# A change to a kernel

A Trainium2 kernel in Tile for eight cores. Each change is traced through the code before it is run; then its result is given, and at the end why.

## The inputs

From the reference program:

~~~python
D_MODEL = 1024
BATCH = 1
SEQ = 512
DEPTH = 2
N_BRANCH = 4
BRANCH_W = D_MODEL // 2
N_GROUPS = 4
GROUP_W = BRANCH_W // N_GROUPS
POOL_WINDOWS = (2, 4, 8, 16)
CONV_K = 31
SHORT_K = 3
CHUNK = 128
N_PIECES = 12
N_BRANCH_COLS = N_PIECES * BRANCH_W
IN_COLS = N_BRANCH_COLS + N_BRANCH * D_MODEL
RMS_EPS = 1e-6
LN_EPS = 1e-5
kernel_name = "hybrid_gated_parallel_mixers"
_first_inputs = setup_float32
_narrow_inputs = setup_float32
~~~

The reference program's inputs, by name, type and shape, before any split over the cores:

~~~text
x: bfloat16 [1, 512, 1024]
norm_g: bfloat16 [2, 1024]
w_in: bfloat16 [2, 1024, 10240]
pool_w: bfloat16 [2, 4, 128, 128]
pool_scale: bfloat16 [2, 512]
conv_w: bfloat16 [2, 31, 512]
conv_b: bfloat16 [2, 512]
conv_ln_g: bfloat16 [2, 512]
conv_ln_b: bfloat16 [2, 512]
sgu_ln_g: bfloat16 [2, 512]
sgu_ln_b: bfloat16 [2, 512]
sgu_w: bfloat16 [2, 4, 128, 128]
sgu_b: bfloat16 [2, 4, 128]
sc_w: bfloat16 [2, 3, 512]
w_branch: bfloat16 [2, 4, 512, 1024]
w_o: bfloat16 [2, 1024, 1024]
final_g: bfloat16 [1024]
~~~

## The kernel

This version passes the check below.

~~~python
import contextlib
import ml_dtypes
import numpy as np
import concourse.bass as bass
from concourse import mybir
BF = mybir.dt.bfloat16
F32 = mybir.dt.float32
I32 = mybir.dt.int32
ALU = mybir.AluOpType
ACTF = mybir.ActivationFunctionType
C8 = ("core_a", "core_b", "hbm")
G4 = ("core_a", "core_b")
GROUPS = [list(range(8))]
WINDOWS = (2, 4, 8, 16)
DEPTH, KT, H, NR, TJ = 2, 8, 256, 8, 32
RS = -0.3125
def input_shard_spec():
    return {
        "pool_w": (None, G4, None, "hbm"),
        "pool_scale": (None, C8),
        "conv_w": (None, None, C8),
        "conv_b": (None, C8),
        "conv_ln_g": (None, C8),
        "conv_ln_b": (None, C8),
        "sgu_ln_g": (None, C8),
        "sgu_ln_b": (None, C8),
        "sgu_w": (None, G4, None, None),
        "sgu_b": (None, G4, None),
        "sc_w": (None, None, C8),
    }
def pool_tables():
    s = np.arange(128)[:, None]
    t = np.arange(128)[None, :]
    out = np.zeros((4, 128, 384), np.float32)
    for g, win in enumerate(WINDOWS):
        d = t - s
        band = ((d >= 0) & (d < win)).astype(np.float32)
        eye = (d == 0).astype(np.float32)
        out[g, :, 0:128] = band / np.minimum(t + 1, win) - eye
        out[g, :, 128:256] = band / win - eye
        d2 = t + 128 - s
        out[g, :, 256:384] = ((d2 >= 0) & (d2 < win)).astype(np.float32) / win
    return out.astype(ml_dtypes.bfloat16)
def kernel(tc, ins, outs):
    nc = tc.nc
    V, S, P, PE, SY = nc.vector, nc.scalar, nc.gpsimd, nc.tensor, nc.sync
    dep = mybir.DependencyInfo(mybir.DependencyClass.Sync, mybir.DependencyReason.DATA)
    ptab = nc.inline_tensor(pool_tables(), name="pooltab")
    eye_np = np.concatenate([np.eye(128), np.tile(np.eye(64), (2, 1)), np.tile(np.eye(32), (4, 4)), np.triu(np.ones((128, 128)))], 1)
    etab = nc.inline_tensor(eye_np.astype(ml_dtypes.bfloat16), name="eyetab")
    with contextlib.ExitStack() as st:
        cst = st.enter_context(tc.sbuf_pool(name="cst", bufs=1))
        wp = st.enter_context(tc.sbuf_pool(name="wts", bufs=1))
        wk = st.enter_context(tc.sbuf_pool(name="wk", bufs=2))
        pp = st.enter_context(tc.psum_pool(name="pp", bufs=2))
        X = [cst.tile([128, 2, 1024], BF, name=f"X{hf}") for hf in range(2)]
        def xload(eng, hf, tt):
            eng.dma_start(out=X[hf][:, tt, :], in_=ins["x"][0, hf * H + tt * 128:hf * H + (tt + 1) * 128, :])
        for tt, eng in ((0, SY), (1, S)):
            for h in range(2):
                eng.dma_start(out=X[0][:, tt, h * 512:(h + 1) * 512], in_=ins["x"][0, tt * 128:(tt + 1) * 128, h * 512:(h + 1) * 512])
        eyes = cst.tile([128, 448], BF, name="eyes")
        S.dma_start(out=eyes[:, 0:192], in_=etab[:, 0:192])
        eye, eye2, tri = eyes[:, 0:128], eyes[:, 128:192], eyes[:, 320:448]
        pid = SY.partition_id()
        grp = pid // 2
        side = pid % 2
        warm = cst.tile([128, 1], F32, name="warm")
        V.memset(warm[:], 0.0)
        S.activation(warm[:], warm[:], ACTF.Sqrt)
        epsr = cst.tile([128, 1], F32, name="epsr")
        V.memset(epsr[:], RS * RS * 1e-6)
        ngr = cst.tile([16, 128], BF, name="ngr")
        S.dma_start(out=ngr[:], in_=ins["norm_g"].rearrange("l (e p) -> (l e) p", p=128))
        PS = cst.tile([20, DEPTH, 128], BF, name="PS")
        V.memset(PS[:], 0.0)
        P.dma_start(out=PS[16:17, :, 0:64], in_=ins["conv_ln_g"].rearrange("(o l) c -> o l c", o=1))
        P.dma_start(out=PS[16:17, :, 64:128], in_=ins["sgu_ln_g"].rearrange("(o l) c -> o l c", o=1))
        P.dma_start(out=PS[17:18, :, 0:64], in_=ins["conv_ln_b"].rearrange("(o l) c -> o l c", o=1))
        P.dma_start(out=PS[17:18, :, 64:128], in_=ins["pool_scale"].rearrange("(o l) c -> o l c", o=1))
        fgN = cst.tile([128, 256], BF, name="fgN")
        blk = cst.tile([128, 128], F32, name="blk")
        epsc = cst.tile([128, 1], F32, name="epsc")
        V.memset(epsc[:], 0.25e-6)
        wrm = cst.tile([128, 256], BF, name="wrm")
        V.memset(wrm[:], 0.0)
        one1 = cst.tile([1, 64], BF, name="one1")
        V.memset(one1[:], 1.0)
        wdma = []
        gate = []
        depth = [3]
        def wload(out, in_):
            i = SY.dma_start(out=out, in_=in_)
            while gate:
                tc.add_manual_dep(i.ins, gate.pop().name, dep, reason="behind this send")
            if len(wdma) >= depth[0]:
                tc.add_manual_dep(i.ins, wdma[-depth[0]].ins.name, dep, reason="pace")
            wdma.append(i)
        W = [{} for _ in range(DEPTH)]
        ptile = cst.tile([128, 384], BF, name="ptile")
        xo = cst.tile([128, 2, 256], BF, name="xo")
        def piece(l, i):
            return ins["w_in"][l, :, i * 512:(i + 1) * 512].rearrange("(k p) c -> p k c", p=128)[:, :, bass.ds(pid * 64, 64)]
        PAIRS = {1: (3, 10), 0: (2, 9), 2: (4, 7), 3: (11, 1), 4: (8, 5)}
        def load_T(l, T):
            W[l][T] = wp.tile([128, KT, 128], BF, name=f"w{l}_{T}")
            for hi in range(2):
                wload(W[l][T][:, :, hi * 64:(hi + 1) * 64], piece(l, PAIRS[T][hi]))
        def load_tm(l):
            W[l]["tm"] = wp.tile([128, KT, 192], BF, name=f"wtm{l}")
            wload(W[l]["tm"][:, :, 0:64], piece(l, 6))
            wload(W[l]["tm"][:, :, 64:192], ins["w_in"][l, :, 0:512].rearrange("(k p) c -> p k c", p=128)[:, :, bass.ds(grp * 128, 128)])
        def branch(q):
            return side * 2 + 1 if q == 0 else (1 - side) * 2
        def load_rest(l):
            w = W[l]
            w["g"] = [wp.tile([128, KT, 256], BF, name=f"wg{l}_{q}") for q in range(2)]
            w["b"] = wp.tile([128, NR, 256], BF, name=f"wb{l}")
            for q in range(2):
                for h in range(2):
                    wload(w["g"][q][:, h * 4:(h + 1) * 4, :],
                          ins["w_in"][l, h * 512:(h + 1) * 512, 6144:10240].rearrange("(k p) c -> p k c", p=128)
                          [:, :, bass.ds(branch(q) * 1024 + grp * 256, 256)])
            for q in range(2):
                wload(w["b"][q * 64:(q + 1) * 64, :, :],
                      ins["w_branch"][l].rearrange("n (r p) d -> p (n r) d", p=64)
                      [:, bass.ds(branch(q) * NR, NR), bass.ds(grp * 256, 256)])
        def load_o(l):
            w = W[l]
            w["o"] = wp.tile([128, KT, 1024], BF, name=f"wo{l}")
            for q in range(KT):
                wload(w["o"][:, q, :], ins["w_o"][l, q * 128:(q + 1) * 128, :])
            if l == 0:
                for g in range(4):
                    SY.dma_start(out=xo[g * TJ:(g + 1) * TJ, :, :],
                                 in_=ins["x"][0].rearrange("(h q) d -> q h d", h=2)[bass.ds(pid * TJ, TJ), :, g * 256:(g + 1) * 256])
        load_T(0, 1)
        SY.dma_start(out=PS[0:16, :, 0:64], in_=ins["conv_w"][:, 0:31:2, :].rearrange("l k c -> k l c"))
        SY.dma_start(out=PS[1:16, :, 64:128], in_=ins["conv_w"][:, 1:31:2, :].rearrange("l k c -> k l c"))
        for row, lo, k in ((18, 64, 0), (18, 0, 1), (19, 64, 2)):
            P.dma_start(out=PS[row:row + 1, :, lo:lo + 64], in_=ins["sc_w"][:, k:k + 1, :].rearrange("l k c -> k l c"))
        load_T(0, 0)
        load_T(0, 2)
        xload(SY, 1, 0)
        xload(SY, 1, 1)
        cbt = cst.tile([128, DEPTH, 64], BF, name="cbt")
        SY.dma_start(out=cbt[:], in_=ins["conv_b"].rearrange("(o l) c -> o l c", o=1).to_broadcast([128, DEPTH, 64]))
        load_T(0, 3)
        load_tm(0)
        SY.dma_start(out=ptile[:], in_=ptab[bass.ds(grp, 1), :, :].rearrange("o s t -> (o s) t"))
        load_T(0, 4)
        pwt = cst.tile([128, DEPTH, 64], BF, name="pwt")
        SY.dma_start(out=pwt[:], in_=ins["pool_w"][:, 0].rearrange("l c d -> c l d"))
        SY.dma_start(out=eyes[:, 192:448], in_=etab[:, 192:448])
        bbt = cst.tile([128, DEPTH, 64], BF, name="bbt")
        SY.dma_start(out=bbt[:], in_=ins["sgu_ln_b"].rearrange("(o l) c -> o l c", o=1).to_broadcast([128, DEPTH, 64]))
        wst = cst.tile([128, DEPTH, 128], BF, name="wst")
        SY.dma_start(out=wst[:], in_=ins["sgu_w"][:, 0].rearrange("l t s -> t l s"))
        sbt = cst.tile([1, DEPTH, 128], BF, name="sbt")
        SY.dma_start(out=sbt[:], in_=ins["sgu_b"].rearrange("l o t -> o l t"))
        fgB = cst.tile([128, 256], BF, name="fgB")
        for g in range(4):
            SY.dma_start(out=fgB[g * TJ:(g + 1) * TJ, :], in_=ins["final_g"][g * 256:(g + 1) * 256].rearrange("(o c) -> o c", o=1).to_broadcast([TJ, 256]))
        load_rest(0)
        load_o(0)
        def rsqrt(x, shape, tag, out):
            y0 = wk.tile(shape, F32, name=f"nr_y{tag}")
            a = wk.tile(shape, F32, name=f"nr_a{tag}")
            b = wk.tile(shape, F32, name=f"nr_b{tag}")
            q = wk.tile(shape, F32, name=f"nr_q{tag}")
            V.tensor_scalar(y0[:].bitcast(I32), x.bitcast(I32), -0.5, float(0x5F3759DF), ALU.mult, ALU.add)
            yield
            V.tensor_tensor(a[:], y0[:], y0[:], ALU.mult)
            yield
            V.tensor_tensor(b[:], a[:], x, ALU.mult)
            yield
            V.scalar_tensor_tensor(q[:], b[:], -4.2, b[:], ALU.add, ALU.mult)
            yield
            V.scalar_tensor_tensor(a[:], q[:], 7.0, b[:], ALU.add, ALU.mult)
            yield
            V.scalar_tensor_tensor(out, a[:], -7.0, y0[:], ALU.add, ALU.mult)
            yield
        dests, order = {}, []
        nosync = mybir.DependencyInfo(mybir.DependencyClass.NoSync, mybir.DependencyReason.DATA)
        def open_cc(key, dst):
            dests[key] = dst
        def send(key, src, **pat):
            dst = dests[key]
            with tc.collective(replica_groups=GROUPS, shared_outs=[dst], sems=1, stream=key[0]) as cc:
                inc = cc.remote_dma_broadcast_einops(dst, src, remote_sem=cc.sems[0], **pat)
                cc.wait_inc(cc.sems[0], inc, acquire=[dst])
            trig = cc.last_trigger.ins
            if order:
                tc.add_manual_dep(trig, order[-1].name, nosync, reason="send order")
            order.append(trig)
        def interleave(*gens):
            gens = list(gens)
            while gens:
                for g in list(gens):
                    try:
                        next(g)
                    except StopIteration:
                        gens.remove(g)
        def ahead(n, g):
            for _ in range(n):
                next(g)
            return g
        def run(gen):
            for _ in gen:
                pass
        HT = {}
        XR = [cst.tile([128, 256], F32, name=f"xr{hf}") for hf in range(2)]
        ngS = cst.tile([128, 16], F32, name="ngS")
        prm = [{} for _ in range(DEPTH)]
        def normT():
            pn = pp.tile([128, 16], BF, tag="tm", bufs=1, name="pn")
            PE.transpose(pn[:], ngr[:], eye[0:16, 0:16])
            V.tensor_scalar(ngS[:], pn[:], RS, None, ALU.mult)
        fn = {}
        def warm_up(n):
            pw = pp.tile([128, 512], F32, tag="bo", bufs=2, name="pw")
            for _ in range(n):
                PE.matmul(pw[:, 0:256], wrm[:, 0:128], wrm[:], start=True, stop=True)
        def first_sq(hf, tt):
            if tt == 0:
                fn[hf] = wk.tile([128, 2], F32, name="ms0")
            junk = wk.tile([128, 1024], BF, name="junk")
            S.activation(junk[:], X[hf][:, tt, :], ACTF.Square, scale=1.0 / 32.0, accum_out=fn[hf][:, tt:tt + 1])
        def first_norm(hf):
            fn[hf] = ms = wk.tile([128, 2], F32, name="ms0")
            for tt in range(2):
                ab = [wk.tile([128, 1], F32, name=f"ab{q}") for q in range(2)]
                ja = wk.tile([128, 512], BF, name="ja")
                S.activation(ja[:], X[hf][:, tt, 0:512], ACTF.Square, scale=1.0 / 32.0, accum_out=ab[0][:])
                jb = wk.tile([128, 512], BF, name="jb")
                half = X[hf][:, tt, 512:1024]
                V.scalar_tensor_tensor(jb[:], half, 1.0 / 1024.0, half, ALU.mult, ALU.mult, accum_out=ab[1][:])
                V.tensor_tensor(ms[:, tt:tt + 1], ab[0][:], ab[1][:], ALU.add)
        def first_scale(hf):
            ms = fn[hf]
            r0 = wk.tile([128, 2], F32, name="r0")
            dg = wk.tile([128, 2, 128], BF, name="dg")
            if hf == 0:
                sq = wk.tile([128, 2], F32, name="sq0")
                for tt in range(2):
                    S.activation(sq[:, tt:tt + 1], ms[:, tt:tt + 1], ACTF.Sqrt, scale=RS * RS, bias=epsr[:])
                    V.reciprocal(r0[:, tt:tt + 1], sq[:, tt:tt + 1])
                    V.tensor_scalar(dg[:, tt, :], eye, r0[:, tt:tt + 1], -1.0, ALU.mult, ALU.mult)
                S.activation(warm[:], warm[:], ACTF.Silu)
            else:
                me = wk.tile([128, 2], F32, name="me0")
                V.tensor_scalar(me[:], ms[:], 1e-6, None, ALU.add)
                run(rsqrt(me[:], [128, 2], "i", r0[:]))
                for tt in range(2):
                    V.tensor_scalar(dg[:, tt, :], eye, r0[:, tt:tt + 1], None, ALU.mult)
            fn[hf] = dg
        def first_T(hf):
            dg = fn[hf]
            HT[0, hf] = wk.tile([128, KT, NR, TJ], BF, name=f"hT{hf}")
            hv = HT[0, hf][:].rearrange("p e r j -> p e (r j)")
            pts = [pp.tile([128, 2, 256], F32, tag="bo" if q % 2 else "zz", bufs=2, name="pt") for q in range(4)]
            for tt in range(2):
                for q in range(4):
                    for e in range(2):
                        PE.matmul(pts[q][:, e, tt * 128:(tt + 1) * 128], X[hf][:, tt, (2 * q + e) * 128:(2 * q + e + 1) * 128], dg[:, tt, :],
                                  start=True, stop=True)
            for q in range(4):
                for e in range(2):
                    g = ngS[:, 2 * q + e:2 * q + e + 1]
                    if q % 2 == 0:
                        V.tensor_scalar(hv[:, 2 * q + e, :], pts[q][:, e, :], g, None, ALU.mult)
                    else:
                        S.activation(hv[:, 2 * q + e, :], pts[q][:, e, :], ACTF.Copy, scale=g)
        def derive_conv(l):
            d = prm[l]
            pv = pp.tile([128, 20], BF, tag="zz", bufs=2, name="pv")
            PE.transpose(pv[:], PS[:, l, :], eye[0:20, 0:20])
            d["vf"] = cst.tile([128, 3], F32, name=f"vf{l}")
            V.memset(d["vf"][0:64, 2:3], 1.0)
            V.tensor_copy(d["vf"][64:128, 2:3], pv[64:128, 17:18])
            V.tensor_scalar(d["vf"][:, 0:1], pv[:, 16:17], RS, None, ALU.mult)
            V.tensor_copy(d["vf"][:, 1:2], pv[:, 17:18])
            cw = cst.tile([128, 18], BF, name=f"cw{l}")
            V.tensor_scalar(cw[:, 0:16], pv[:, 0:16], 0.5, None, ALU.mult)
            V.tensor_copy(cw[:, 16:18], pv[:, 18:20])
            d["D"] = cst.tile([128, 18, 64], BF, name=f"D{l}")
            for eng, lo, hi in ((P, 0, 6), (V, 6, 18)) if l == 0 else ((V, 0, 18),):
                eng.tensor_tensor(d["D"][:, lo:hi, :], cw[:, lo:hi].unsqueeze(2).to_broadcast([128, hi - lo, 64]),
                                  eye2.unsqueeze(1).to_broadcast([128, hi - lo, 64]), ALU.mult)
            d["cb"] = cbt[:, l, :]
            d["pw"] = pwt[:, l, :]
        def derive_sgu(l):
            d = prm[l]
            pw_ = pp.tile([128, 128], BF, tag="zz", bufs=2, name="pw_")
            PE.transpose(pw_[:], wst[:, l, :], eye)
            d["wsT"] = cst.tile([128, 128], BF, name=f"wsT{l}")
            V.tensor_tensor(d["wsT"][:], pw_[:], tri, ALU.mult)
        def derive_R(l):
            d = prm[l]
            pr = pp.tile([128, 128], F32, tag="zz", bufs=2, name="pr")
            PE.matmul(pr[64:128, :], bbt[:, l, :], d["wsT"][:], start=True, stop=False)
            PE.matmul(pr[64:128, :], one1[:], sbt[:, l, :], start=False, stop=True)
            d["R"] = cst.tile([128, 128], F32, name=f"R{l}")
            V.tensor_copy(d["R"][64:128, :], pr[64:128, :])
        state = {}
        def proj(l, hf, out, wt):
            hT = HT[l, hf]
            for k in range(KT):
                PE.matmul(out.rearrange("p (r j) -> p r j", j=TJ), wt[:, k, :], hT[:, k, :, :], start=(k == 0), stop=(k == KT - 1))
        def T_tile(name):
            return pp.tile([128, 512], F32, tag="T", bufs=3, name=name)
        def zz(shape, name, dt=F32):
            return pp.tile(shape, dt, tag="zz", bufs=2, name=name)
        def open_a(l, hf):
            s = state[l, hf] = {}
            s["YV"] = wk.tile([128, 2, 2, 64], F32, name="YV")
            s["bs"] = wk.tile([128, 4, 6], F32, name="bs")
            s["bg"] = wk.tile([128, NR, 4, 6], F32, name=f"bg{hf}")
            open_cc(("c1", l, hf), s["bg"][:].rearrange("p r a b -> p r (a b)"))
            s["ZG"] = wk.tile([128, NR, H], BF, name="ZG")
            open_cc(("c2", l, hf), s["ZG"][:])
            s["ZS"] = wk.tile([128, 4, 2, H], BF, name="ZS")
        def open_b(l, hf):
            s = state[l, hf]
            s["MR"] = wk.tile([128, NR, 2, TJ], BF, name="MR")
            open_cc(("c4", l, hf), s["MR"][:])
            if l + 1 < DEPTH:
                HT[l + 1, hf] = wk.tile([128, KT, NR, TJ], BF, name=f"hT{hf}")
                open_cc(("c5", l, hf), HT[l + 1, hf][:])
            else:
                s["og"] = wk.tile([128, NR, 256], BF, name="og")
                for g in range(4):
                    open_cc((f"c6{g}", l, hf), s["og"][g * TJ:(g + 1) * TJ])
        def a1(l, hf, hook=None):
            a1_mm(l, hf, hook)
            a1_out(l, hf)
        def a1_mm(l, hf, hook=None):
            s, w = state[l, hf], W[l]
            if (l, hf) == (0, 0):
                p1 = s["p1"] = T_tile("p1")[:, 0:256]
            else:
                p1 = s["p1"] = pp.tile([128, 256], F32, tag="bo", bufs=2, name="p1")
            p01 = pp.tile([128, 512], F32, tag="tm", bufs=1, name="p01") if (l, hf) == (0, 1) else T_tile("p01")
            proj(l, hf, p1[:], w[1])
            if hook:
                hook()
            proj(l, hf, p01[:, 0:256], w[0])
            s["p01"] = p01
        def a1_out(l, hf):
            s = state[l, hf]
            p01 = s["p01"]
            sg = wk.tile([128, H], BF, name="sg")
            S.activation(sg[0:64, :], s["p1"][0:64, :], ACTF.Tanh, scale=0.5)
            S.activation(sg[64:128, :], s["p1"][64:128, :], ACTF.Copy)
            Y = s["Y"] = wk.tile([128, 288], BF, name=f"Y{hf}")
            CX = s["CX"] = wk.tile([128, H + 2], BF, name=f"CX{hf}")
            if hf == 0:
                V.memset(Y[0:64, 0:30], 0.0)
                V.memset(CX[64:128, 0:2], 0.0)
            else:
                V.tensor_copy(Y[0:64, 0:30], state[l, 0]["Y"][0:64, 256:286])
                V.tensor_copy(CX[64:128, 0:2], state[l, 0]["CX"][64:128, 256:258])
            V.memset(Y[64:128, 0:1], 0.0)
            V.scalar_tensor_tensor(Y[0:64, 30:286], sg[0:64, :], 1.0, p01[0:64, 0:256], ALU.add, ALU.mult)
            V.tensor_tensor(CX[64:128, 2:258], sg[64:128, :], p01[64:128, 0:256], ALU.mult)
            V.tensor_copy(Y[64:128, 1:287], Y[0:64, 0:286])
            V.tensor_copy(CX[0:64, 0:H], CX[64:128, 1:H + 1])
        def a_tm(l, hf):
            s, w = state[l, hf], W[l]
            hT = HT[l, hf]
            ptm = pp.tile([128, 2, 192], F32, tag="tm", bufs=1, name="ptm")
            for tt in range(2):
                for k in range(KT):
                    PE.matmul(ptm[:, tt, :], hT[:, k, 4 * tt:4 * tt + 4, :], w["tm"][:, k, :], start=(k == 0), stop=(k == KT - 1))
            YV, bs = s["YV"], s["bs"]
            S.activation(YV[:, :, 1, :], ptm[:, :, 0:64], ACTF.Copy)
            px = s["px"] = wk.tile([128, 2, 128], BF, name=f"px{hf}")
            S.activation(px[:], ptm[:, :, 64:192], ACTF.Copy)
            for i in (1, 3):
                V.bn_stats(bs[:, i, :], YV[:, i // 2, i % 2, :])
        def a_conv(l, hf):
            s, d = state[l, hf], prm[l]
            Y, YV, bs = s["Y"], s["YV"], s["bs"]
            pcv = pp.tile([128, 2, 64], F32, tag="bo", bufs=2, name="pcv")
            for tt in range(2):
                for j in range(16):
                    PE.matmul(pcv[:, tt, :], Y[:, 2 * j + tt * 128:2 * j + tt * 128 + 128], d["D"][:, j, :], start=(j == 0), stop=(j == 15))
            V.tensor_tensor(YV[:, :, 0, :], pcv[:], d["cb"].unsqueeze(1).to_broadcast([128, 2, 64]), ALU.add)
            for i in (0, 2):
                V.bn_stats(bs[:, i, :], YV[:, i // 2, i % 2, :])
        def a_c1(l, hf):
            send(("c1", l, hf), state[l, hf]["bs"][:].rearrange("p a b -> p (a b)"), repeat="R p f -> S p R f")
        def a_T2(l, hf):
            s, w = state[l, hf], W[l]
            s["p23"] = T_tile("p23")
            proj(l, hf, s["p23"][:, 0:256], w[2])
        def a_T3(l, hf):
            s, w = state[l, hf], W[l]
            proj(l, hf, s["p23"][:, 256:512], w[3])
            gt = s["gt"] = wk.tile([128, 512], BF, name="gt")
            S.activation(gt[:], s["p23"][:], ACTF.Silu)
        def a_pool(l, hf):
            s, px = state[l, hf], state[l, hf]["px"]
            ppl = zz([128, H], "ppl")
            for tt in range(2):
                first = hf == 0 and tt == 0
                o = ppl[:, tt * 128:(tt + 1) * 128]
                PE.matmul(o, px[:, tt, :], ptile[:, 0:128] if first else ptile[:, 128:256], start=True, stop=first)
                if not first:
                    prev = px[:, 0, :] if tt else state[l, 0]["px"][:, 1, :]
                    PE.matmul(o[:, 0:16], prev, ptile[:, 256:272], start=False, stop=True)
            pl = s["pl"] = wk.tile([128, H], BF, name="pl")
            S.activation(pl[:], ppl[:], ACTF.Copy)
        def a_T4(l, hf, hook=None):
            s, w, d = state[l, hf], W[l], prm[l]
            CX = s["CX"]
            s["p4"] = T_tile("p4")
            proj(l, hf, s["p4"][:, 0:256], w[4])
            if hook:
                hook()
            a_pool(l, hf)
            pz1 = s["pz1"] = zz([128, H], "pz1")
            PE.matmul(pz1[0:64, :], d["D"][:, 16, :], CX[:, 0:H], start=True, stop=False)
            PE.matmul(pz1[0:64, :], d["D"][64:128, 17, :], CX[64:128, 2:2 + H], start=False, stop=True)
            PE.matmul(pz1[64:128, :], d["pw"], s["pl"][:], start=True, stop=True)
        def g_ug(l, hf):
            s = state[l, hf]
            gt, p4 = s["gt"], s["p4"]
            V.tensor_tensor(gt[0:64, 256:512], gt[0:64, 256:512], p4[0:64, 0:256], ALU.mult)
            yield
            V.tensor_tensor(gt[64:128, 0:256], gt[64:128, 0:256], p4[64:128, 0:256], ALU.mult)
            yield
        def g_Z1(l, hf):
            s, d = state[l, hf], prm[l]
            Z1 = s["Z1"] = wk.tile([128, H], BF, name="Z1")
            V.scalar_tensor_tensor(Z1[:], s["pz1"][:], d["vf"][:, 2:3], s["gt"][:, 256:512], ALU.mult, ALU.mult)
            yield
        def z1_copy(l, hf):
            s = state[l, hf]
            S.activation(s["ZS"][:, :, 1, :], s["Z1"][:].unsqueeze(1).to_broadcast([128, 4, H]), ACTF.Copy)
        def a_gate(l, hf, i, h):
            s, w = state[l, hf], W[l]
            if i == 0 and h == 0:
                s["tg"] = wk.tile([128, 2, 512], BF, name="tg")
            if h == 0:
                s["pg"] = T_tile("pg")
            proj(l, hf, s["pg"][:, h * 256:(h + 1) * 256], w["g"][h][:, :, (1 - i) * 128:(2 - i) * 128])
            if h == 1:
                S.activation(s["tg"][:, i, :], s["pg"][:], ACTF.Tanh, scale=0.5)
        def g_ln(l, hf):
            s = state[l, hf]
            bg, YV = s["bg"], s["YV"]
            mv = wk.tile([128, 4, 2], F32, name="mv")
            for i in range(4):
                V.bn_aggr(mv[:, i, :], bg[:, :, i, :])
            yield
            ve = wk.tile([128, 4], F32, name="ve")
            V.tensor_scalar(ve[:], mv[:, :, 1], 1e-5, None, ALU.add)
            yield
            rs = wk.tile([128, 4], F32, name="rsl")
            yield from rsqrt(ve[:], [128, 4], "l", rs[:])
            s["yv"] = wk.tile([128, 2, 2, 64], BF, name="yv")
            nb = wk.tile([128, 4], F32, name="nb")
            V.scalar_tensor_tensor(nb[:], mv[:, :, 0], -1.0, rs[:], ALU.mult, ALU.mult)
            s["ln"] = mv, rs, nb
            yield
        def ln_out(l, hf):
            s = state[l, hf]
            YV = s["YV"]
            mv, rs, nb = s["ln"]
            yv = s["yv"]
            for i in (0, 2):
                S.activation(yv[:, i // 2, i % 2, :], YV[:, i // 2, i % 2, :], ACTF.Identity, scale=rs[:, i:i + 1], bias=nb[:, i:i + 1])
            for i in (1, 3):
                V.tensor_scalar(yv[:, i // 2, i % 2, :], YV[:, i // 2, i % 2, :], mv[:, i, 0:1], rs[:, i:i + 1], ALU.subtract, ALU.mult)
        def a_z0(l, hf):
            s, d = state[l, hf], prm[l]
            yv = s["yv"]
            pz0 = zz([128, H], "pz0")
            for tt in range(2):
                PE.matmul(pz0[64:128, tt * 128:(tt + 1) * 128], yv[:, tt, 1, :], d["wsT"][:], start=True, stop=True)
                PE.matmul(pz0[0:64, tt * 128:(tt + 1) * 128], yv[:, tt, 0, :], eye, start=True, stop=True)
            cs = s["cs"] = wk.tile([128, H], BF, name="cs")
            s["pz0"] = pz0
            S.activation(cs[0:64, :], pz0[0:64, :], ACTF.Silu, scale=d["vf"][0:64, 0:1], bias=d["vf"][0:64, 1:2])
        def z0_out(l, hf):
            z0_dve(l, hf)
            z0_send(l, hf)
        def z0_dve(l, hf):
            s, d = state[l, hf], prm[l]
            gt, cs, pz0 = s["gt"], s["cs"], s["pz0"]
            Z0 = wk.tile([128, H], BF, name="Z0")
            V.scalar_tensor_tensor(cs[64:128, :].rearrange("p (a t) -> p a t", a=2), pz0[64:128, :].rearrange("p (a t) -> p a t", a=2),
                                   d["vf"][64:128, 0:1], d["R"][64:128, :].unsqueeze(1).to_broadcast([64, 2, 128]), ALU.mult, ALU.add)
            V.tensor_tensor(Z0[:], cs[:], gt[:, 0:256], ALU.mult)
            s["Z0"] = Z0
        def z0_send(l, hf):
            s = state[l, hf]
            Z0 = s["Z0"]
            V.tensor_copy(s["ZS"][:, :, 0, :], Z0[:].unsqueeze(1).to_broadcast([128, 4, H]))
            send(("c2", l, hf), s["ZS"][:].rearrange("p c s f -> p (c s) f"), rearrange="R p S f -> S p R f")
        def b_last_mm():
            s, w = state[1, 1], W[1]
            zg = s["ZG"]
            s["bl"] = []
            for t in range(2):
                ps = [zz([128, 128], "bl") if t == 0 else T_tile("bl") for _ in range(2)]
                s["bl"].append(ps)
                for r in range(NR):
                    for q in range(2):
                        rows = slice(q * 64, (q + 1) * 64)
                        PE.matmul(ps[q][:, 0:128], w["b"][rows, r, 0:128], zg[rows, r, t * 128:(t + 1) * 128], start=(r == 0), stop=(r == NR - 1))
        def b_last_merge():
            s = state[1, 1]
            for t in range(2):
                m = [wk.tile([128, 128], BF, name=f"ml{q}") for q in range(2)]
                for q in range(2):
                    V.scalar_tensor_tensor(m[q][:], s["tg"][:, 1, q * H + t * 128:q * H + (t + 1) * 128], 1.0, s["bl"][t][q][:, 0:128], ALU.add, ALU.mult)
                V.tensor_tensor(s["mg"][:, 4 * t:4 * t + 4, 0, :], m[0][:].rearrange("p (s j) -> p s j", j=TJ),
                                m[1][:].rearrange("p (s j) -> p s j", j=TJ), ALU.add)
            send(("c4", 1, 1), s["mg"][:], rearrange="R p S t j -> S p R t j")
        def b_res():
            s = state[1, 1]
            s["xh"] = wk.tile([128, 256], BF, name="xh")
            s["xl"] = wk.tile([128, 256], BF, name="xl")
            V.tensor_scalar(s["xh"][:], XR[1][:], 2.0, None, ALU.mult)
            V.scalar_tensor_tensor(s["xl"][:], XR[1][:], 2.0, s["xh"][:], ALU.mult, ALU.subtract)
        def b_res_mm():
            s = state[1, 1]
            s["pl_"] = T_tile("pxl")
            for n, q in enumerate(("xh", "xl")):
                PE.matmul(s["pl_"][:, 0:256], eye, s[q][:], start=(n == 0), stop=False)
        def b_last_o():
            s, w = state[1, 1], W[1]
            MS, px_ = s["MS"], s["pl_"]
            for r in range(NR):
                for g in range(4):
                    PE.matmul(px_[g * TJ:(g + 1) * TJ, 0:256], MS[:, r // 2, r % 2, :], w["o"][:, r, g * 256:(g + 1) * 256], start=False, stop=(r == NR - 1),
                              tile_position=(0, g * TJ))
            sj = wk.tile([128, 256], BF, name="sj")
            ssq = s["ssq"] = wk.tile([128, 1], F32, name="ssq")
            S.activation(sj[:], px_[:, 0:256], ACTF.Square, scale=1.0 / 64.0, accum_out=ssq[:])
            b_sq(1, 1)
            sd = wk.tile([128, 1], F32, name="sd")
            S.activation(sd[:], s["psq"][:], ACTF.Sqrt, scale=4.0 * RS * RS)
            s["rr"] = wk.tile([128, 1], F32, name="rr")
            V.reciprocal(s["rr"][:], sd[:])
        def b_mm(l, hf, z):
            s, w = state[l, hf], W[l]
            if z:
                ps = [pp.tile([128, H], F32, tag="bo", bufs=2, name="bo") for _ in range(2)]
            else:
                ps = [zz([128, H], "bo") for _ in range(2)]
            s["bo", z] = ps
            zg = s["ZG"]
            for r in range(NR):
                for q in range(2):
                    rows = slice(q * 64, (q + 1) * 64)
                    PE.matmul(ps[q][:], w["b"][rows, r, z * 128:(z + 1) * 128], zg[rows, r, :], start=(r == 0), stop=(r == NR - 1))
        def g_merge(l, hf, z):
            s = state[l, hf]
            if z:
                s["mg"] = wk.tile([128, NR, 2, TJ], BF, name="mg")
            m = [wk.tile([128, H], BF, name=f"m{z}{q}") for q in range(2)]
            for q in range(2):
                V.scalar_tensor_tensor(m[q][:], s["tg"][:, 1 - z, q * H:(q + 1) * H], 1.0, s["bo", z][q][:], ALU.add, ALU.mult)
                yield
            V.tensor_tensor(s["mg"][:, :, z, :], m[0][:].rearrange("p (s j) -> p s j", j=TJ), m[1][:].rearrange("p (s j) -> p s j", j=TJ), ALU.add)
            yield
            if not z:
                send(("c4", l, hf), s["mg"][:], rearrange="R p S t j -> S p R t j")
        def b_merge(l, hf, z):
            run(g_merge(l, hf, z))
        def b_ms(l, hf):
            s = state[l, hf]
            MR = s["MR"]
            MS = s["MS"] = wk.tile([128, 4, 2, TJ], BF, name="MS")
            mv_ = MR[:].rearrange("p (c s) t j -> p c s (t j)", s=2)
            V.tensor_tensor(MS[:].rearrange("p c t j -> p c (t j)"), mv_[:, :, 0, :], mv_[:, :, 1, :], ALU.add)
        def b_o(l, hf):
            s, w = state[l, hf], W[l]
            MS = s["MS"]
            px_ = zz([128, 256], "px_")
            for r in range(NR):
                for g in range(4):
                    PE.matmul(px_[g * TJ:(g + 1) * TJ, :], MS[:, r // 2, r % 2, :], w["o"][:, r, g * 256:(g + 1) * 256], start=(r == 0), stop=(r == NR - 1),
                              tile_position=(0, g * TJ))
            V.scalar_tensor_tensor(XR[hf][:], px_[:], 0.5, XR[hf][:] if l else xo[:, hf, :], ALU.mult, ALU.add)
            sj = wk.tile([128, 256], BF, name="sj")
            ssq = s["ssq"] = wk.tile([128, 1], F32, name="ssq")
            S.activation(sj[:], XR[hf][:], ACTF.Square, scale=1.0 / 32.0, accum_out=ssq[:])
        def b_sq(l, hf):
            s = state[l, hf]
            psq = s["psq"] = pp.tile([128, 1], F32, tag="tm", bufs=1, name="psq")
            PE.matmul(psq[:], blk[:], epsc[:], start=True, stop=False)
            PE.matmul(psq[:], blk[:], s["ssq"][:], start=False, stop=True)
        def g_rms(l, hf):
            s = state[l, hf]
            rr = s["rr"] = wk.tile([128, 1], F32, name="rr")
            yield from rsqrt(s["psq"][:], [128, 1], "r", rr[:])
            if l + 1 < DEPTH:
                hs = s["hs"] = wk.tile([128, 256], BF, name="hs")
                V.tensor_scalar(hs[:], XR[hf][:], rr[:], None, ALU.mult)
                yield
        def b_hT(l, hf):
            s = state[l, hf]
            pth = pp.tile([128, 2, 128], BF, tag="bo", bufs=2, name="pth")
            for h in range(2):
                PE.transpose(pth[:, h, :], s["hs"][:, h * 128:(h + 1) * 128], eye)
            hsd = wk.tile([128, KT, TJ], BF, name="hsd")
            nrm = ngS[:, (l + 1) * 8:(l + 2) * 8].rearrange("p (g h) -> p h g", h=2).unsqueeze(3).to_broadcast([128, 2, 4, TJ])
            V.tensor_tensor(hsd[:].rearrange("p (g h) j -> p h g j", h=2), pth[:].rearrange("p h (g j) -> p h g j", j=TJ), nrm, ALU.mult)
            send(("c5", l, hf), hsd[:], repeat="R p e j -> S p e R j")
        def fin_out(l, hf):
            s = state[l, hf]
            ot = wk.tile([128, 256], BF, name="ot")
            V.scalar_tensor_tensor(ot[:], s["pl_"][:, 0:256] if hf else XR[hf][:], s["rr"][:], (fgN if hf else fgB)[:], ALU.mult, ALU.mult)
            og = s["og"]
            for g in range(4):
                rows = slice(g * TJ, (g + 1) * TJ)
                send((f"c6{g}", l, hf), ot[rows, :], repeat="R p f -> S p R f")
                (SY if hf == 0 else (SY, S)[g % 2]).dma_start(
                    out=outs[0][0, hf * H:(hf + 1) * H, g * 256:(g + 1) * 256].rearrange("(r p) c -> p r c", p=TJ),
                    in_=og[rows])
        EN = mybir.EngineType
        with tc.manual_schedule(engines={EN.PE, EN.DVE, EN.Activation}):
            c00, c01, c10, c11 = (0, 0), (0, 1), (1, 0), (1, 1)
            first_norm(0)
            first_scale(0)
            warm_up(27)
            normT()
            first_T(0)
            open_a(*c00)
            a1(*c00, lambda: (derive_conv(0), first_sq(1, 0)))
            first_sq(1, 1)
            a_T2(*c00)
            first_scale(1)
            a_conv(*c00)
            a_T3(*c00)
            first_T(1)
            a_tm(*c00)
            a_c1(*c00)
            a_T4(*c00)
            run(g_ug(*c00))
            derive_sgu(0)
            run(g_Z1(*c00))
            z1_copy(*c00)
            run(g_ln(*c00))
            ln_out(*c00)
            open_a(*c01)
            a1_mm(*c01)
            a_T2(*c01)
            derive_R(0)
            a_z0(*c00)
            a_gate(*c00, 0, 0)
            z0_out(*c00)
            a1_out(*c01)
            a_gate(*c00, 0, 1)
            derive_conv(1)
            a_gate(*c00, 1, 0)
            derive_sgu(1)
            a_gate(*c00, 1, 1)
            V.tensor_scalar(fgN[:], fgB[:], -RS, None, ALU.mult)
            V.tensor_scalar(fgB[:], fgB[:], RS, None, ALU.mult)
            V.tensor_copy(blk[:], eyes[:, 192:320])
            open_b(*c00)
            b_mm(*c00, 1)
            b_merge(*c00, 1)
            b_mm(*c00, 0)
            b_merge(*c00, 0)
            gate.append(order[-1])
            load_T(1, 1)
            load_T(1, 0)
            a_conv(*c01)
            a_tm(*c01)
            a_c1(*c01)
            a_T3(*c01)
            b_ms(*c00)
            b_o(*c00)
            a_T4(*c01, lambda: b_sq(*c00))
            interleave(ahead(3, g_ln(*c01)), g_rms(*c00))
            ln_out(*c01)
            a_gate(*c01, 0, 0)
            b_hT(*c00)
            gate.append(order[-1])
            load_tm(1)
            run(g_ug(*c01))
            run(g_Z1(*c01))
            a_z0(*c01)
            z1_copy(*c01)
            z0_out(*c01)
            gate.append(order[-1])
            load_T(1, 2)
            load_T(1, 3)
            load_T(1, 4)
            load_rest(1)
            a_gate(*c01, 0, 1)
            a_gate(*c01, 1, 0)
            a_gate(*c01, 1, 1)
            derive_R(1)
            open_a(*c10)
            open_b(*c01)
            a1(*c10)
            b_mm(*c01, 1)
            b_merge(*c01, 1)
            b_mm(*c01, 0)
            b_merge(*c01, 0)
            a_conv(*c10)
            a_tm(*c10)
            a_c1(*c10)
            a_T2(*c10)
            b_ms(*c01)
            b_o(*c01)
            a_T3(*c10)
            b_sq(*c01)
            a_T4(*c10)
            interleave(ahead(3, g_ln(*c10)), g_rms(*c01))
            ln_out(*c10)
            run(g_ug(*c10))
            a_gate(*c10, 0, 0)
            run(g_Z1(*c10))
            b_hT(*c01)
            a_z0(*c10)
            z1_copy(*c10)
            z0_out(*c10)
            gate.append(order[-1])
            load_o(1)
            a_gate(*c10, 0, 1)
            a_gate(*c10, 1, 0)
            a_gate(*c10, 1, 1)
            open_a(*c11)
            open_b(*c10)
            a1(*c11)
            a_T2(*c11)
            a_conv(*c11)
            a_tm(*c11)
            a_c1(*c11)
            a_T3(*c11)
            b_mm(*c10, 1)
            b_merge(*c10, 1)
            b_mm(*c10, 0)
            b_merge(*c10, 0)
            run(g_ln(*c11))
            ln_out(*c11)
            a_T4(*c11)
            run(g_ug(*c11))
            a_z0(*c11)
            run(g_Z1(*c11))
            z1_copy(*c11)
            z0_out(*c11)
            a_gate(*c11, 0, 0)
            b_ms(*c10)
            a_gate(*c11, 0, 1)
            b_o(*c10)
            a_gate(*c11, 1, 0)
            b_sq(*c10)
            run(g_rms(*c10))
            fin_out(*c10)
            b_res()
            open_b(*c11)
            b_mm(*c11, 1)
            b_merge(*c11, 1)
            a_gate(*c11, 1, 1)
            S.activation(warm[:], warm[:], ACTF.Sqrt)
            b_res_mm()
            b_last_mm()
            b_last_merge()
            warm_up(14)
            b_ms(*c11)
            b_last_o()
            fin_out(*c11)
~~~

## The check

Each version is built for the chip and then run in the instruction-level simulator with its race detector on. The run must end, and the outputs must be finite and agree with the reference within bounds. A version can fail by a data race, a semaphore race, a deadlock, NaN or inf, wrong values, a read of memory that it has not written, or a refusal by the build. The simulator fills memory that was never written with NaN and refuses most reads of bytes that still belong to an earlier tile. Tile gives a tile its slot at its first write; tiles of one tag take their slots in the order in which the code first writes them, while other ready work may be reordered; a deadlock over slots is found when the kernel is built.

## Change 1, to the kernel above

~~~diff
--- before.py
+++ after.py
@@ -201,6 +201,9 @@
                         next(g)
                     except StopIteration:
                         gens.remove(g)
+        def chain(*gens):
+            for g in gens:
+                yield from g
         def ahead(n, g):
             for _ in range(n):
                 next(g)
@@ -627,7 +630,7 @@
             c00, c01, c10, c11 = (0, 0), (0, 1), (1, 0), (1, 1)
             first_norm(0)
             first_scale(0)
-            warm_up(27)
+            warm_up(23)
             normT()
             first_T(0)
             open_a(*c00)
@@ -737,18 +740,17 @@
             a_c1(*c11)
             a_T3(*c11)
             b_mm(*c10, 1)
-            b_merge(*c10, 1)
             b_mm(*c10, 0)
-            b_merge(*c10, 0)
-            run(g_ln(*c11))
+            a_T4(*c11)
+            interleave(ahead(2, g_merge(*c10, 1)), g_ln(*c11))
             ln_out(*c11)
-            a_T4(*c11)
             run(g_ug(*c11))
+            a_gate(*c11, 0, 0)
+            run(g_Z1(*c11))
             a_z0(*c11)
-            run(g_Z1(*c11))
             z1_copy(*c11)
             z0_out(*c11)
-            a_gate(*c11, 0, 0)
+            b_merge(*c10, 0)
             b_ms(*c10)
             a_gate(*c11, 0, 1)
             b_o(*c10)
~~~

### Trace

1. The hunks in the diff's order.
 - A generator helper `chain` is added. It touches no buffer.
 - `warm_up(27)` becomes `warm_up(23)`: four fewer matmuls into `pw` (PSUM tag `bo`), reading `wrm`.
 - In the c11 section, `b_merge(*c10, 1)` becomes `ahead(2, g_merge(*c10, 1))` interleaved with `g_ln(*c11)`. `a_T4(*c11)` (tags `T`, `zz`) moves up to directly behind `b_mm(*c10, 0)` (tag `zz`).
 - `a_gate(*c11, 0, 0)` (tag `T`, buffer `tg`) and `g_Z1(*c11)` move before `a_z0`.
 - `b_merge(*c10, 0)`, with its send of key c4, moves from before `g_ln` to after `z0_out(*c11)`.

2. `chain` has no caller in the printed code, so nothing is emitted from it.

3. `warm_up(23)`: `pw` is written by PE with `start=True, stop=True`, and no line reads it. `wrm` is zeroed by `V.memset(wrm[:], 0.0)`. The count changes timing only.

4. Does the split merge for z=1 keep its order? `g_merge` allocates `mg`, then yields after q=0 and after q=1, so `ahead(2, ...)` issues both `scalar_tensor_tensor` instructions. The first trip of `interleave` issues the `tensor_tensor` into `mg[:, :, 1, :]`, then the `bn_aggr` calls. The next trip ends the merge generator, since `if not z` is false, and `g_ln` runs on alone. All four inputs are `bo` and `tg` data of c10, written earlier. Closed.

5. Are there enough `T` banks (bufs=3)? The first c11 tiles in write order are p01, p23, p4 and pg. The fourth needs p01's slot, whose reads are in `a1_out(*c11)`, earlier on DVE. `tg` has two slots, for c10 and c11, and c10's is still held by the late merge. That fits.

6. Are there enough `zz` banks (bufs=2)? The pools take T 3 + tm 1 + bo 2 + zz 2 = 8 banks, all that PSUM has per partition, as the Trainium skill's PSUM page gives them.
 - `b_mm(*c10, 0)` takes the branch `ps = [zz([128, H], "bo") for _ in range(2)]` and writes both: q=0 takes one slot, q=1 the other.
 - Earlier `zz` tiles (pz0 of c10, and px_ of c01 before it) have their readers earlier in the order, so these two writes can be placed.
 - The only readers of these two tiles are in `g_merge(*c10, 0)`: `s["bo", z][q][:]` with z=0.

7. Next comes `a_T4(*c11)`. `proj(... s["p4"] ...)` is a `T` tile and goes through. Then `a_pool` does `ppl = zz([128, H], "ppl")` and PE writes it with tt=0. That is the third `zz` tile while both slots are held. Its slot is free only once DVE has read the q=0 tile in `g_merge(*c10, 0)`. `pz1 = s["pz1"] = zz([128, H], "pz1")` likewise needs the q=1 tile released.

8. Can DVE reach that merge first? The block runs under `tc.manual_schedule(engines={EN.PE, EN.DVE, EN.Activation})`, so DVE keeps the written order. It runs:
 - the z=1 merge and `g_ln`, needing `bg` from the c1 send, issued before;
 - the DVE half of `ln_out`;
 - `g_ug`, needing `p4` from before the block and `gt` from `a_T3`;
 - then `g_Z1`.

 `g_Z1` reads `s["pz1"][:]`, which PE writes only after ppl. Only behind it, and behind `z0_dve`, does `b_merge(*c10, 0)` stand.

9. The cycle: PE at ppl waits for DVE's `g_merge(*c10, 0)`; DVE at `g_Z1` waits for PE's pz1; pz1 stands behind ppl on PE and also needs `s["pl"]`, which ScalarE copies from ppl. In the old order `b_merge(*c10, 0)` came before `a_T4(*c11)`, which freed both slots. Could other work break the tie? DMAs and sends do not read those tiles, and the three engines involved are the ones with fixed order. No escape is visible.

10. Could the tile instead be released early and the merge then read foreign bytes? A release depends on all accessors of the tile, including the late merge, so the slot is withheld rather than overwritten. That rules out a stale read as the first fault.

11. Remaining places. The c4 send of c10 now follows c2 of c11 in `order`; its consumer `b_ms(*c10)` comes after it in the text, and every core has the same order. Were the two `b_mm(*c10, 0)` tiles released, `a_z0` after `g_Z1` would take a third `zz` tile, pz0, in ppl's slot, which `pl` would have drained. Neither adds a fault.

12. The finding is the `zz` cycle of steps 6 to 9. It holds on every schedule because PE, DVE and ScalarE orders are fixed, and a slot deadlock is found at build. The forecast is a deadlock.

Verdict before the run: it deadlocks (chance of passing: 3 in 100).

### Result

The version deadlocked.

~~~text
concourse.bass_interp.DeadlockException: Deadlock detected!
Tile ppl_1474 (needed by I-1475, InstMatmult from kernel.py::411) is waiting for a slot of tag 'zz' of pool 'pp' (bufs=2); all of that tag's slots are held by bo_1447, bo_1448.
If the tiles on a line above must be live at the same time, raise bufs= for their tag or give some of them another tag.
Core 0, ins I-1476, InstMatmult from kernel.py::414 deadlocked waiting for instruction I-1475, InstMatmult from kernel.py::411 to start in instruction I-1476
Core 0, ins I-1477, InstMatmult from kernel.py::411 deadlocked waiting for instruction I-1476, InstMatmult from kernel.py::414 to start in instruction I-1477
Core 0, ins I-1477, InstMatmult from kernel.py::411 deadlocked waiting for instruction I-1475, InstMatmult from kernel.py::411 to start in instruction I-1477
Core 0, ins I-1478, InstMatmult from kernel.py::414 deadlocked waiting for instruction I-1476, InstMatmult from kernel.py::414 to start in instruction I-1478
Core 0, ins I-1478, InstMatmult from kernel.py::414 deadlocked waiting for instruction I-1477, InstMatmult from kernel.py::411 to start in instruction I-1478
Core 0, ins I-1480, InstActivation from kernel.py::416 deadlocked waiting for instruction I-1478, InstMatmult from kernel.py::414 to complete in instruction I-1480
Core 0, ins I-1480, InstActivation from kernel.py::416 deadlocked waiting for instruction I-1476, InstMatmult from kernel.py::414 to complete in instruction I-1480
Core 0, ins I-1480, InstActivation from kernel.py::416 deadlocked waiting for instruction I-1477, InstMatmult from kernel.py::411 to complete in instruction I-1480
Core 0, ins I-1480, InstActivation from kernel.py::416 deadlocked waiting for instruction I-1475, InstMatmult 
~~~

## Trying a fix

Steps 6 to 9 found this fault: bo_1447 and bo_1448 are the `b_mm(*c10, 0)` tiles, ppl_1474 the third `zz` tile. The repair moves `b_mm(*c10, 0)` directly before its late merge, keeping the merge's new place; moving it merely before `a_T4` would block pz0.

~~~diff
--- before.py
+++ after.py
@@ -741,5 +741,4 @@
             a_T3(*c11)
             b_mm(*c10, 1)
-            b_mm(*c10, 0)
             a_T4(*c11)
             interleave(ahead(2, g_merge(*c10, 1)), g_ln(*c11))
@@ -751,4 +750,5 @@
             z1_copy(*c11)
             z0_out(*c11)
+            b_mm(*c10, 0)
             b_merge(*c10, 0)
             b_ms(*c10)
~~~

The `zz` order becomes ppl, pz1, pz0, bo, bo, px_. Copying pl frees ppl, `g_Z1` frees pz1, `z0_dve` frees pz0, and the merge frees bo before px_, each without waiting for a later PE write. ZG and tg keep c10 and c11 in two slots. The remaining risk is the c4 send now behind c2 of c11, which could expose an unordered remote increment; data dependencies still look complete. Chance of passing: 86 in 100.

The patched version passed the check.

The run passed, so the `zz` cycle is cured and no race over the later c4 send showed; on a chip nothing was run. Given up is the early place of `b_mm(*c10, 0)` on PE. The cause's "moving it merely before `a_T4` would block pz0" is false: it already stood there and blocked `ppl`. Merely behind `a_T4`, it would block `pz0`. Neither hunk was tested alone.

## Why change 1 failed

The deciding rule comes from the code and the message: `bufs=2`, fixed orders under `manual_schedule`, and a slot is held until its last reader. In the kernel before the change, `b_merge(*c10, 0)` stood directly behind `b_mm(*c10, 0)` and before `a_T4(*c11)`, so both slots were released before `ppl` needed one.

On a chip. The build stops while the instructions are being ordered, so no program exists and nothing reaches a chip.

The trace in hindsight. Steps 6 to 9 decided it. The message confirms that `ppl` is blocked and that the two `bo` tiles hold the slots; the printed part does not reach the DVE half of the cycle, which is read from the code.

Step 6 is incomplete in "pz0 of c10, and px_ of c01 before it". The `zz` order there is `px_` of c01, then `ppl`, `pz1` and `pz0` of c10. The readers of `ppl` and `pz1` come earlier too, so its conclusion stands.

Step 7 is too strict in saying that `pz1` needs the q=1 tile released. Once `ppl` has a slot and ScalarE has copied it into `pl`, `pz1` can take that slot instead. For the cycle it is enough that `ppl` finds both slots held while `g_Z1`, which waits for `pz1`, stands ahead of `g_merge(*c10, 0)` on DVE.

Step 8 is false in "needing `p4` from before the block", if the block is the `manual_schedule` block that the step names: `p4` is written by `proj` inside the moved `a_T4(*c11)`, ahead of `ppl`.

The result settles the doubts of steps 9 and 10: nothing broke the tie, and the slot was withheld rather than overwritten. The trace named no second fault, and none showed in the patched version, which keeps the c4 send of c10 behind c2 of c11, as in step 11.

To carry over. When a consumer is moved later under a fixed engine schedule, count the tiles of its tag still unread at each new first write. Then check that the engine which must free a slot does not first wait for a tile written behind the blocked one.
